# Transformer block: modulated feed-forward, attention, convolution and gated-mixing branches

A Trainium2 kernel in raw Bass, and a series of changes to it. Each change is traced through the code, then its result is given.

The kernel runs one transformer block on 512 tokens of width 1024 as five hand-synchronised instruction queues. Weights arrive in chunks through a ring of four slots; ScalarE writes a high part (`wh`), VectorE the remainder (`wl`, counted by `w_lo`), and TensorE multiplies the high and low parts into PSUM banks. Stages follow one another as feed-forward, attention, convolution, merge and project, with `ada_reduce` on TensorE and `modulation` on VectorE supplying the adaptive shifts, gains and gates through bank 6. Semaphores alone order the queues, and the `ahead` credits give many of them a head start, so that a wait for a count such as `m + 3` means two credits and `m + 1` finished steps.

## The inputs

The reference program's inputs, by name, type and shape:

~~~text
x: float32 [1, 512, 1024]
c: float32 [1, 1024]
w_ada: float32 [1, 1024, 9216]
b_ada: float32 [1, 9216]
norm1_g: float32 [1, 1024]
ffn1_w_gu: float32 [1, 1024, 5632]
ffn1_w_down: float32 [1, 2816, 1024]
norm2_g: float32 [1, 1024]
w_mix_in: float32 [1, 1024, 5120]
b_merge: float32 [1, 2, 1024]
conv_w: float32 [1, 3, 512]
w_conv_out: float32 [1, 512, 1024]
w_attn_out: float32 [1, 512, 1024]
w_out: float32 [1, 1024, 1024]
norm3_g: float32 [1, 1024]
ffn2_w_gu: float32 [1, 1024, 5632]
ffn2_w_down: float32 [1, 2816, 1024]
final_g: float32 [1024]
p_2: float32 [1, 1, 512, 256]
norm_mix_g_2: float32 [1, 1024]
w_in_2: float32 [1, 1024, 7184]
b_f_2: float32 [1, 16]
gmlp_ln_g_2: float32 [1, 1024]
gmlp_ln_b_2: float32 [1, 1024]
gmlp_w_s_2: float32 [1, 8, 128, 128]
gmlp_b_s_2: float32 [1, 8, 128]
w_branch_a_2: float32 [1, 1024, 1024]
w_branch_b_2: float32 [1, 1024, 1024]
w_out_2: float32 [1, 1024, 1024]
norm_ffn_g_2: float32 [1, 1024]
w_up_2: float32 [1, 1024, 5632]
conv_w_2: float32 [1, 3, 5632]
conv_b_2: float32 [1, 5632]
w_down_2: float32 [1, 2816, 1024]
norm_ple_g_2: float32 [1, 1024]
w_ple_2: float32 [1, 256, 1024]
w_ple_gate_2: float32 [1, 1024, 1024]
norm_final_g_2: float32 [1024]
~~~

## The kernel

This version passes the check below. Parts that the changes do not touch are left out, as marked.

~~~python
from contextlib import ExitStack
import concourse.bass as bass
from concourse import mybir
F32 = mybir.dt.float32
F32R = mybir.dt.float32r
ACT = mybir.ActivationFunctionType
ALU = mybir.AluOpType
AX_X = mybir.AxisListType.X
P = 128
S = 512
D = 1024
DT = D // P
DFF = 2816
FT = DFF // P
ST = S // P
HD = 64
AW = 512
AT = AW // P
EPS = 1e-6
NEG = -1e30
Q_SCALE = HD ** -0.5
RING = 4
LEAD = 3
SLOT = 8 * P
FFN_PARTS = [(0, 12, (6, 6)), (12, 10, (5, 5))]
Q_OFF = {3: 0, 2: 512, 0: 896, 1: 1024}
K_OFF = {0: 0, 1: 512, 3: 896, 2: 1024}
PACK = 1280
T_PARTS = [((0,), 0, 512), ((1, 3), 512, 512), ((2,), 1024, 256)]
B_DENSE, B_S, B_T, B_O = 0, 1, 4, 7
# ... lines 31 to 40 left out
def ffn_chunks(base):
    out = []
    for _, tiles, _ in FFN_PARTS:
        out.append((base, base + 2 * tiles))
        base += 2 * tiles + 2 * DT
    return out
def build(nc, a, out):
    AT_ = plan()
    N_CHUNKS = AT_["end"]
    ctx = ExitStack()
    with ctx:
# ... lines 52 to 62 left out
        def sem(name):
            return ctx.enter_context(nc.semaphore(name))
# ... lines 65 to 92 left out
        def rows(n):
            return region + n * row
# ... lines 95 to 156 left out
        def zeros(t):
            return (t["qh"][HD:P, 0:S], t["qh"][0:HD, S:2 * S], t["ql"][HD:P, 0:S], t["ql"][0:HD, S:2 * S],
                    t["vh"][:, :], t["vl"][:, :])
        ps = ctx.enter_context(nc.psum_tensor("ps", [P, 8 * S], F32))
        def bank(b, c0=0, w=S, p0=0, p1=P):
            return ps[p0:p1, b * S + c0:b * S + c0 + w]
        def tile(t, m, w=S):
            if isinstance(m, int):
                return t[:, m * w:(m + 1) * w]
            return t[:, bass.ds(m * w, w)]
        def v_head(t, hh):
            x = hh * (S + HD)
            return t[:, x:x + S].rearrange("p (j c) -> p j c", j=ST)[:, :, 0:HD]
        def v_bank(hh):
            return bank(B_T + 1).rearrange("p (j h d) -> p j h d", j=ST, h=2)[:, :, hh, :]
# ... lines 172 to 174 left out
        VROWS = (120, 120, 100)
# ... lines 176 to 197 left out
        ada0 = sem("ada0")
        ada_ld = [sem(f"ada_ld{r}") for r in range(2)]
        ada_mul, ada_add = sem("ada_mul"), sem("ada_add")
        ada_red = sem("ada_red")
        mods_done = sem("mods_done")
        derived = sem("derived")
        def Sems(tag, names):
            return {n: sem(tag + "_" + n) for n in names.split()}
        F = Sems("ffn", "pre step gate prod hi lo res")
        ORDER = {"ffn1": 0, "ffn2": 1, "ffn3": 2, "merge1": 0, "merge2": 1}
        A = {"att1": Sems("att1", "q_hi q_lo k_hi k_lo vt v_tr v_hi v_lo f s s_free p t t_hi t_lo av o_hi o_lo na e ln sp c"),
             "att2": Sems("att2", "q_hi q_lo k_hi k_lo vt v_tr v_hi v_lo f f_tr f_tok s s_free nm ri p t t_hi t_lo av o_hi o_lo ncm")}
        CV = Sems("conv1", "c v y hi lo init")
        MG = Sems("merge", "sa sb t1 t2 sum hi lo")
        FG = Sems("fgate", "y ny e ln sp cum hi init done")
        G = Sems("gmlp", "stat aggr sd rinv ld0 ld1 ld2 ld3 mask0 mask w_tr w_hi w_lo n1 n2 n3 v_hi v_lo mix z bs a a_hi a_lo")
        PL = Sems("ple", "ld tr hi lo sg t h")
        FN = Sems("final", "ld tr sq sum rms inv y")
        zeroed = sem("zeroed")
        out_done = sem("out_done")
        chunks = {k: ffn_chunks(AT_[k]) for k in ("ffn1", "ffn2", "ffn3")}
        RES_ROUND = {"ffn1": 1, "out1": 2, "ffn2": 3, "out2": 5, "ffn3": 6}
        FFN_NORM = {"ffn1": 0, "ffn2": 2, "ffn3": 4}
        N_VECS, N_SETUP = 18, 10
        vscr = place("vscr", [P, 3 * P], F32, base_addr + 12 * DT * S - 6 * P * 4)
        sneg, cneg, ones_f = (vscr[:, x * P:(x + 1) * P] for x in range(3))
        gmask = place("gmask", [P, P], F32, rows(13) + 1536)
        def ahead(n, *sems):
            return [(x, n) for x in sems]
        CREDITS_PE = ahead(RING, chunk_done) + ahead(1, A["att1"]["av"], A["att2"]["av"], G["mix"])
        CREDITS_ACT = ahead(2, F["gate"], F["hi"], CV["c"], G["z"], PL["sg"]) \
            + ahead(1, MG["sa"], MG["sb"], A["att1"]["p"], A["att2"]["s_free"])
        CREDITS_DVE = ahead(RING, w_lo) + ahead(8, F["step"]) \
            + ahead(2, F["prod"], F["lo"], F["res"]) \
            + ahead(2, h_new, u_ready, CV["v"], G["w_lo"], G["bs"], G["a"], PL["t"]) \
            + ahead(1, ssq_add, MG["t1"], MG["t2"], MG["lo"], A["att1"]["o_lo"], A["att2"]["o_lo"], A["att1"]["s_free"], A["att2"]["p"], A["att2"]["f_tok"], G["v_lo"], G["a_lo"])
        block = ctx.enter_context(nc.Block())
        @block.sync
        def _(sp):
            def load(c, it, src):
                r, kt = c % RING, src.shape[1]
                dst = raw[:, r * SLOT:r * SLOT + kt * P].rearrange("p (k n) -> p k n", n=P)
                sp.wait_ge(w_lo, c + 1 + it)
                sp.sem_inc(slots_taken, 1)
                sp.dma_start(dst, src).then_inc(raw_ld[r], 16)
            def weight(w, k0, kt, col):
                v = w.rearrange("(k p) n -> p k n", p=P)[:, k0:k0 + kt]
                return v[:, :, col:col + P] if isinstance(col, int) else v[:, :, bass.ds(col, P)]
# ... lines 246 to 327 left out
        def _(pe):
# ... lines 329 to 332 left out
            def dense(c, it, b, kt, xh, xl, k0=0, first=True, last=True, ready=None):
                r = c % RING
                pe.wait_ge(w_lo, RING + c + 1 + it)
                for k in range(kt):
                    if ready is not None:
                        pe.wait_ge(ready[0], ready[1] + k + 1)
                    w = slice(r * SLOT + k * P, r * SLOT + (k + 1) * P)
                    x = slice((k0 + k) * S, (k0 + k + 1) * S)
                    mm = mm3(bank(b), wh[:, w], wl[:, w], xh[:, x], xl[:, x], first and k == 0, last and k == kt - 1)
                mm.then_inc(chunk_done, 1)
# ... lines 343 to 353 left out
            def u_at(norm):
                return (u_ready, 2 + 8 * norm)
            def mean_square(q):
                pe.wait_ge(ssq_add, 9 * q + 10)
                pe.matmul(bank(B_O), mean_w[:, :], ssq[:, :], start=True, stop=True).then_inc(ms_done, 1)
            def ffn(f, conv):
                s_, q, n0, r0 = F, RES_ROUND[f], FT * ORDER[f], DT * ORDER[f]
                for part, ((j0, tiles, kts), (gb, db)) in enumerate(zip(FFN_PARTS, chunks[f])):
                    def up(i, s):
                        if conv:
                            pe.wait_ge(s_["step"], 4 * (j0 + s // 2) + 2 * (s % 2) + 2 + 8 * i)
                        else:
                            pe.wait_ge(s_["gate"] if s % 2 == 0 else s_["prod"], n0 + j0 + s // 2 + 1 + 2 * i)
                        dense(gb + s, 4 * i, s, DT, uh, ul)
                    if part == 0:
                        dense_pair(gb, (0, 1), DT, uh, ul, u_at(FFN_NORM[f]))
                        up(0, 2)
                        up(0, 3)
                    with pe.Fori(1 - part, tiles // 2) as i:
                        for s in range(4):
                            up(i, s)
                    if f == "ffn1":
                        ada_reduce(part)
                    if part == 1:
                        pe.wait_ge(s_["res"], 2 + r0 + DT)
                    with pe.Fori(0, DT // 2) as i:
                        for mm in range(2):
                            if part == 0:
                                pe.wait_ge(s_["res"], r0 + mm + 1 + 2 * i)
                            else:
                                pe.wait_ge(h_new, 8 * q + mm + 1 + 2 * i)
                            for x in range(2):
                                k0 = x * kts[0]
                                dense(db + 2 * mm + x, 4 * i, 4 + mm, kts[x], ah, al, k0, x == 0, x == 1,
                                      (s_["lo"], 2 + n0 + j0 + k0) if mm == 0 else None)
            def ada_reduce(group):
                count = 1 if group == 3 else 2
                pe.wait_ge(ada_add, 8 * (2 * group + count))
                for v in range(count):
                    for m in range(DT):
                        x = pe.matmul(bank(6, v * DT + m, 1), ada_acc[:, v * D + m * P:v * D + (m + 1) * P],
                                      one_col[:, :], start=True, stop=True, skip_group_check=True)
                x.then_inc(ada_red, 1)
# ... lines 397 to 425 left out
            def attention(name, t, kind, pairs, norm):
# ... lines 427 to 435 left out
                def body(p, last):
# ... lines 437 to 464 left out
                    if kind == 2:
                        for j in range(ST):
                            mm = pe.transpose(bank(B_T, j * P, P), tmp[:, j * P:(j + 1) * P], ident[:, :])
                        mm.then_inc(A_["f_tr"], 1)
                if kind == 1:
                    dense_pair(nb, (B_DENSE, B_T), DT, uh, ul, u_at(norm))
                else:
                    dense_pair(nb - 1, (B_T + 2, B_DENSE), DT, uh, ul, u_at(norm))
                    dense(nb + 1, 0, B_T, DT, uh, ul)
                head_scores(0, 0)
                with pe.Fori(0, pairs - 1) as p:
                    body(p, False)
                body(pairs - 1, True)
            def merge(name, xa, xb, kt, ready_a, ready_b):
                nb, n0 = AT_[name], DT * ORDER[name]
                def gates(m):
                    for s, free in enumerate((MG["sa"], MG["sb"])):
                        pe.wait_ge(free, m + (n0 + 1))
                        if name == "merge2":
                            pe.wait_ge(G["z"], DT + 1 + s)
                        dense(nb + s, 4 * m, s, DT, uh, ul)
                def branches(m):
                    for s, free, x in ((2, MG["t1"], xa), (3, MG["t2"], xb)):
                        pe.wait_ge(free, m + (n0 + 1))
                        dense(nb + s, 4 * m, s, kt, x[0], x[1])
                gates(0)
                if name == "merge2":
                    mix_group(DT // 4 - 1, 3)
                for sm, v in (ready_a, ready_b):
                    pe.wait_ge(sm, v)
                branches(0)
                with pe.Fori(1, DT) as m:
                    gates(m)
                    branches(m)
            def project(name, xh, xl):
                nb, q, n0 = AT_[name], RES_ROUND[name], DT * ORDER["merge" + name[-1]]
                def tile_of(i, s):
                    pe.wait_ge(h_new, 8 * q + s - 1 + 4 * i)
                    dense(nb + s, 4 * i, 4 + s, DT, xh, xl)
                dense_pair(nb, (4, 5), DT, xh, xl, (MG["lo"], n0 + 1))
                tile_of(0, 2)
                tile_of(0, 3)
                with pe.Fori(1, DT // 4) as i:
                    for s in range(4):
                        tile_of(i, s)
# ... lines 510 to 527 left out
                for m in range(DT):
                    mm = pe.matmul(bank(6, v * DT + m, 1), ada_acc[:, v * D + m * P:v * D + (m + 1) * P],
                                   one_col[:, :], start=True, stop=True, skip_group_check=True)
            mm.then_inc(ada_red, 1)
            ffn("ffn1", False)
            mean_square(1)
            pe.wait_ge(setup_r, 4)
            attention("att1", t1, 1, 4, 1)
            ada_reduce(2)
            nb = AT_["conv1"]
            with pe.Fori(0, AT // 2) as i:
                for s in range(4):
                    pe.wait_ge(CV["c"] if s % 2 == 0 else CV["v"], s // 2 + 1 + 2 * i)
                    dense(nb + s, 4 * i, s, DT, uh, ul)
            pe.wait_ge(CV["c"], 2 + AT)
            pe.wait_ge(CV["v"], 2 + AT)
            merge("merge1", (y1h, y1l), (o1h, o1l), AT, (CV["lo"], AT), (A["att1"]["o_lo"], 1 + 4))
            pe.wait_ge(mods_done, 4)
            ada_reduce(3)
            pe.wait_ge(mods_done, 5)
            project("out1", m1h, m1l)
            mean_square(2)
            ffn("ffn2", False)
            mean_square(3)
            mean_square(4)
            attention("att2", t2, 2, 8, 3)
            nb = AT_["zu"]
            pe.wait_ge(A["att2"]["f_tok"], 1 + 8)
            def gate_group(i, s):
                m = 4 * i + s
                pe.wait_ge(G["z"], m + 1)
                dense(nb + s, 4 * i, s % 2, DT, uh, ul)
                pe.wait_ge(G["mask"], m + 1)
                pe.wait_ge(G["w_lo"], m + 1)
                pe.transpose(bank(4 + s % 2, 0, P), gsm[s][:, 0:P], ident[:, :]).then_inc(G["w_tr"], 1)
            def mix_group(i, s):
                m = 4 * i + s
                pe.wait_ge(G["w_lo"], m + 3)
                pe.wait_ge(G["v_lo"], m + 2)
                pe.wait_ge(G["bs"], m + 1)
                for b in range(ST):
                    v = slice(b * P, (b + 1) * P)
                    w = slice((s % 2) * P, (s % 2 + 1) * P)
                    mm = mm3(bank(2 + s % 2, b * P, P), gvh[:, v], gvl[:, v], gwh[:, w], gwl[:, w], True, True)
                mm.then_inc(G["mix"], 1)
            gate_group(0, 0)
            with pe.Fori(0, DT // 4 - 1) as i:
                for s in range(4):
                    if s < 3:
                        gate_group(i, s + 1)
                    else:
                        gate_group(i + 1, 0)
                    mix_group(i, s)
            for s in range(3):
                gate_group(DT // 4 - 1, s + 1)
                mix_group(DT // 4 - 1, s)
            merge("merge2", (gah, gal), (o2h, o2l), DT, (G["a_lo"], DT + 1), (A["att2"]["o_lo"], 1 + 8))
            project("out2", m2h, m2l)
            mean_square(5)
            ffn("ffn3", True)
            mean_square(6)
            pe.wait_ge(PL["ld"], 16)
            for m in range(2):
                for b in range(ST):
                    mm = pe.transpose(bank(4 + m, b * P, P), ptok[:, b * 256 + m * P:b * 256 + (m + 1) * P], ident[:, :])
                mm.then_inc(PL["tr"], 1)
            nb = AT_["ple"]
            pe.wait_ge(PL["lo"], 2)
            def embed(i, r):
                pe.wait_ge(PL["t"], r + 1 + 2 * i)
                dense(nb + 2 + r, 4 * i, 2 * r + 1, 2, pxh, pxl)
            dense_pair(nb, (0, 2), DT, uh, ul, u_at(5))
# ... lines 600 to 613 left out
        def _(act):
            def split(c, it):
                r = c % RING
                w = slice(r * SLOT, (r + 1) * SLOT)
                act.wait_ge(raw_ld[r], 16 * (c // RING + 1) + 4 * it)
                act.wait_ge(chunk_done, c + 1 + it)
                act.activation(wh[:, w], raw[:, w], ACT.Copy).then_inc(w_hi, 1)
            def done(c, it):
                act.wait_ge(chunk_done, RING + c + 1 + it)
# ... lines 623 to 629 left out
            def norm(q, k, shift):
                if q > 0:
                    root(q)
                with act.Fori(0, DT // 2) as i:
                    for r in range(2):
                        m = 2 * i + r
                        act.wait_ge(norm_t, 8 * k + r + 1 + 2 * i)
                        src = tmp[:, r * S:(r + 1) * S]
                        if shift is None:
                            act.activation(tile(uh, m), src, ACT.Copy).then_inc(norm_hi, 1)
                        else:
                            act.activation(tile(uh, m), src, ACT.Identity, bias=mods[:, bass.ds(2 * i + (shift + r), 1)]).then_inc(norm_hi, 1)
            def ffn(f, conv):
                s_, q, n0, r0 = F, RES_ROUND[f], FT * ORDER[f], DT * ORDER[f]
                for part, ((j0, tiles, kts), (gb, db)) in enumerate(zip(FFN_PARTS, chunks[f])):
                    if not conv:
                        act.preload_act_table(ACT.Silu)
                    else:
                        act.preload_act_table(ACT.Gelu_apprx_tanh)
                    with act.Fori(0, tiles // 2) as i:
                        for r in range(2):
                            c, j = gb + 2 * r, 2 * i + (j0 + r)
                            buf = slice(r * S, (r + 1) * S)
                            split(c + LEAD, 4 * i)
                            done(c, 4 * i)
                            if conv:
                                act.wait_ge(s_["prod"], 1 + n0 + j)
                                act.activation(tmp[:, buf], bank(2 * r), ACT.Identity, bias=cols[:, bass.ds(2 * i + (C_CB + j0 + r), 1)],
                                               scale=cols[:, bass.ds(2 * i + (C_CW2 + j0 + r), 1)]).then_inc(s_["pre"], 1)
                                split(c + 1 + LEAD, 4 * i)
                                done(c + 1, 4 * i)
                                act.activation(sq[:, buf], bank(2 * r + 1), ACT.Identity, bias=cols[:, bass.ds(2 * i + (C_CB + FT + j0 + r), 1)],
                                               scale=cols[:, bass.ds(2 * i + (C_CW2 + FT + j0 + r), 1)]).then_inc(s_["pre"], 1)
                                act.wait_ge(s_["step"], 4 * j + 10)
                                act.activation(tmp[:, buf], tmp[:, buf], ACT.Gelu_apprx_tanh).then_inc(s_["pre"], 1)
                            else:
                                act.wait_ge(s_["prod"], 1 + n0 + j)
                                act.activation(sq[:, buf], bank(2 * r), ACT.Silu).then_inc(s_["gate"], 1)
                                split(c + 1 + LEAD, 4 * i)
                            act.wait_ge(s_["prod"], 3 + n0 + j)
                            act.activation(tile(ah, 2 * i + r), prod[:, buf], ACT.Copy).then_inc(s_["hi"], 1)
                    with act.Fori(0, DT // 2) as i:
                        for r in range(2):
                            for x in range(2):
                                split(db + 2 * r + x + LEAD, 4 * i)
                            if part == 1:
                                square_tile(q, 2 * i + r, r)
            def attention(name, t, kind, pairs):
                A_, nb = A[name], AT_[name]
                def q_hi(c, it, p):
                    done(c, it)
                    act.activation(t["qh"][0:HD, 0:S], bank(B_DENSE, 0, S, 0, HD), ACT.Copy, scale=Q_SCALE)
                    act.activation(t["qh"][HD:P, S:2 * S], bank(B_DENSE, 0, S, HD, P), ACT.Copy, scale=Q_SCALE).then_inc(A_["q_hi"], 1)
                def k_hi(c, it, b=B_DENSE):
                    done(c, it)
                    act.activation(t["kh"][:, :], bank(b), ACT.Copy).then_inc(A_["k_hi"], 1)
                def log_terms(p, hh):
                    x0 = t["x"][:, 0:PACK]
                    act.wait_ge(A_["s"], 2 * p + (hh + 1))
                    act.wait_ge(A_["p"], 2 * p + (hh + 1))
                    act.activation(x0, bank(B_S, 0, PACK), ACT.Abs).then_inc(A_["na"], 1)
                    act.wait_ge(A_["na"], 2 * p + (hh + 1))
                    act.activation(x0, x0, ACT.Exp, scale=-1.0).then_inc(A_["e"], 1)
                    act.wait_ge(A_["e"], 2 * p + (hh + 1))
                    act.activation(x0, x0, ACT.Ln, bias=one_col[:, 0:1]).then_inc(A_["ln"], 1)
                def probabilities(p, hh):
                    pr = hh * PACK
                    if kind == 1:
                        act.wait_ge(A_["s_free"], 2 * p + (hh + 2))
                        act.activation(t["pr"][:, pr:pr + PACK], t["x"][:, 0:PACK], ACT.Exp).then_inc(A_["p"], 1)
                    else:
# ... lines 701 to 768 left out
            def merge(name, mh, bias):
                s_, nb, n0 = MG, AT_[name], DT * ORDER[name]
                act.preload_act_table(ACT.Sigmoid)
                with act.Fori(0, DT) as m:
                    for s, (sg, used) in enumerate(((s_["sa"], s_["t1"]), (s_["sb"], s_["t2"]))):
                        split(nb + s + LEAD, 4 * m)
                        done(nb + s, 4 * m)
                        act.wait_ge(used, m + (n0 + 1))
                        kw = {} if bias is None else {"bias": cols[:, bass.ds(m + (bias + DT * s), 1)]}
                        act.activation(tmp[:, s * S:(s + 1) * S], bank(s), ACT.Sigmoid, **kw).then_inc(sg, 1)
                    split(nb + 2 + LEAD, 4 * m)
                    split(nb + 3 + LEAD, 4 * m)
                    act.wait_ge(s_["sum"], m + (n0 + 1))
                    act.activation(tile(mh, m), sq[:, 0:S], ACT.Copy).then_inc(s_["hi"], 1)
            def project(name):
                nb, q = AT_[name], RES_ROUND[name]
                with act.Fori(0, DT // 4) as i:
                    for s in range(4):
                        split(nb + s + LEAD, 4 * i)
                        square_tile(q, 4 * i + s, s % 2)
# ... lines 789 to 883 left out
        def _(dve):
            def split(c, it):
                r = c % RING
                w = slice(r * SLOT, (r + 1) * SLOT)
                dve.wait_ge(w_hi, c + 1 + it)
                dve.tensor_tensor(wl[:, w], raw[:, w], wh[:, w].bitcast(F32), ALU.subtract).then_inc(w_lo, 1)
            def done(c, it):
                dve.wait_ge(chunk_done, RING + c + 1 + it)
            def clear_sum(q):
                dve.memset(ssq[:, :], 0.0).then_inc(ssq_add, 1)
            def add_square(q, m, r):
                dve.wait_ge(sq_done, m + (8 * q + 1))
                dve.wait_ge(ssq_add, m + (9 * q + 2))
                dve.tensor_tensor(ssq[:, :], ssq[:, :], sq[:, r * S:(r + 1) * S], ALU.add).then_inc(ssq_add, 1)
            def inverse(q):
                dve.wait_ge(rms_done, q + 1)
                dve.reciprocal(inv[:, :], rt[:, :]).then_inc(inv_done, 1)
                dve.wait_ge(inv_done, q + 1)
            def norm(q, k, gain, shift):
                if q > 0:
                    inverse(q)
                with dve.Fori(0, DT // 2) as i:
                    for r in range(2):
                        dve.wait_ge(u_ready, 8 * k + r + 1 + 2 * i)
                        g = gain[0][:, bass.ds(2 * i + (gain[1] + r), 1)]
                        dve.scalar_tensor_tensor(tmp[:, r * S:(r + 1) * S], tile(h, 2 * i + r), g, inv[:, :],
                                                 ALU.mult, ALU.mult).then_inc(norm_t, 1)
                    for r in range(2):
                        m = 2 * i + r
                        dve.wait_ge(norm_hi, 8 * k + r + 1 + 2 * i)
                        src = tmp[:, r * S:(r + 1) * S]
                        if shift is None:
                            dve.tensor_tensor(tile(ul, m), src, tile(uh, m).bitcast(F32), ALU.subtract).then_inc(u_ready, 1)
                        else:
                            dve.scalar_tensor_tensor(tile(ul, m), src, mods[:, bass.ds(2 * i + (shift + r), 1)],
                                                     tile(uh, m).bitcast(F32), ALU.add, ALU.subtract).then_inc(u_ready, 1)
            def modulation(n, v0, count):
                dve.wait_ge(ada_red, n)
                dve.tensor_tensor(mods[:, v0 * DT:(v0 + count) * DT], bank(6, 0, count * DT),
                                  cols[:, C_BADA + v0 * DT:C_BADA + (v0 + count) * DT], ALU.add).then_inc(mods_done, 1)
                dve.wait_ge(mods_done, n)
            def gain_of(l, c_norm, n):
                v = (3 * l + 1) * DT
                dve.scalar_tensor_tensor(gains[:, l * DT:(l + 1) * DT], mods[:, v:v + DT], 1.0, cols[:, c_norm:c_norm + DT],
                                         ALU.add, ALU.mult).then_inc(derived, 1)
                dve.wait_ge(derived, n)
            def half_gate(l, col, n):
                v = (3 * l + 2) * DT
                dve.tensor_scalar(small[:, col:col + DT], mods[:, v:v + DT], 0.5, None, ALU.mult).then_inc(derived, 1)
                dve.wait_ge(derived, n)
# ... lines 934 to 939 left out
            def ffn(f, conv, gate):
                s_, q, n0, r0 = F, RES_ROUND[f], FT * ORDER[f], DT * ORDER[f]
                for part, ((j0, tiles, kts), (gb, db)) in enumerate(zip(FFN_PARTS, chunks[f])):
                    with dve.Fori(0, tiles // 2) as i:
                        for r in range(2):
                            c, j = gb + 2 * r, 2 * i + (j0 + r)
                            buf = slice(r * S, (r + 1) * S)
                            other = bank(2 * r + 1)
                            if conv:
                                for x, acc in enumerate((tmp, sq)):
                                    split(c + x + LEAD, 4 * i)
                                    dve.wait_ge(s_["pre"], 3 * j + (x + 1))
                                    for tap, c_w in ((1, C_CW1), (2, C_CW0)):
                                        if tap == 2:
                                            dve.wait_ge(s_["step"], 4 * j + (2 * x + 9))
                                        part_ = acc[:, r * S + tap:(r + 1) * S]
                                        w_ = cols[:, bass.ds(2 * i + (c_w + x * FT + j0 + r), 1)]
                                        dve.scalar_tensor_tensor(part_, bank(2 * r + x, 0, S - tap), w_, part_,
                                                                 ALU.mult, ALU.add).then_inc(s_["step"], 1)
                                dve.wait_ge(s_["pre"], 3 * j + 3)
                                dve.wait_ge(s_["step"], 4 * j + 12)
                                factors = (tmp[:, buf], sq[:, buf])
                            else:
                                split(c + LEAD, 4 * i)
                                dve.wait_ge(s_["gate"], j + (n0 + 3))
                                done(c + 1, 4 * i)
                                factors = (sq[:, buf], other)
                            dve.wait_ge(s_["lo"], j + (n0 + 1))
                            dve.tensor_tensor(prod[:, buf], factors[0], factors[1], ALU.mult).then_inc(s_["prod"], 1)
                            if not conv:
                                split(c + 1 + LEAD, 4 * i)
                            dve.wait_ge(s_["hi"], j + (n0 + 3))
                            dve.tensor_tensor(tile(al, 2 * i + r), prod[:, buf], tile(ah, 2 * i + r).bitcast(F32),
                                              ALU.subtract).then_inc(s_["lo"], 1)
                    if part == 0 and f == "ffn1":
                        modulation(2, 2, 2)
                        half_gate(0, M_G0, 2)
                    if part == 1:
                        if f == "ffn1":
                            modulation(3, 4, 2)
                            gain_of(1, C_N2, 3)
                        clear_sum(q)
                        dve.wait_ge(s_["res"], 2 + r0 + DT)
                    with dve.Fori(0, DT // 2) as i:
                        for r in range(2):
                            for x in range(2):
                                split(db + 2 * r + x + LEAD, 4 * i)
                            done(db + 2 * r + 1, 4 * i)
                            residual(2 * i + r, 4 + r, gate, s_["res"] if part == 0 else h_new)
                            if part == 1:
                                add_square(q, 2 * i + r, r)
            def attention(name, t, kind, pairs):
                A_, nb = A[name], AT_[name]
                def q_lo(p):
                    dve.wait_ge(A_["q_hi"], p + 1)
                    for hh, (p0, p1) in enumerate(((0, HD), (HD, P))):
                        c_ = slice(hh * S, (hh + 1) * S)
                        x = dve.scalar_tensor_tensor(t["ql"][p0:p1, c_], bank(B_DENSE, 0, S, p0, p1), Q_SCALE,
                                                     t["qh"][p0:p1, c_].bitcast(F32), ALU.mult, ALU.subtract)
                    x.then_inc(A_["q_lo"], 1)
                def k_lo(p, b=B_DENSE):
                    dve.wait_ge(A_["k_hi"], p + 1)
                    dve.tensor_tensor(t["kl"][:, :], bank(b), t["kh"][:, :].bitcast(F32), ALU.subtract).then_inc(A_["k_lo"], 1)
                def forget_row(p, hh):
                    o = onehot[0:64, hh:hh + 1] if isinstance(p, int) else onehot[0:64, bass.ds(2 * p + (2 + hh), 1)]
                    dve.tensor_scalar(ncm[hh][:, :], ncum[:, :].bitcast(F32), o, None, ALU.mult).then_inc(A_["ncm"], 1)
                def forget_sums():
                    dve.wait_ge(FG["ln"], 1)
                    dve.scalar_tensor_tensor(sq[0:16, 0:S], tmp[0:16, 0:S], 0.0, sq[0:16, 0:S], ALU.max, ALU.add).then_inc(FG["sp"], 1)
                    dve.wait_ge(FG["sp"], 1)
                    dve.tensor_tensor_scan(sq[0:16, S:2 * S], sq[0:16, 0:S], sq[0:16, 0:S], 0.0, ALU.add, ALU.max).then_inc(FG["cum"], 1)
                    dve.wait_ge(FG["hi"], 1)
                    dve.tensor_tensor(ncum[32:48, :], sq[0:16, S:2 * S], ncum[0:16, :].bitcast(F32), ALU.subtract).then_inc(FG["done"], 1)
                    dve.wait_ge(FG["done"], 5)
                    for hh in range(2):
                        dve.tensor_scalar(ncm[hh][:, :], ncum[:, :].bitcast(F32), onehot[0:64, hh:hh + 1], None, ALU.mult).then_inc(A_["ncm"], 1)
# ... lines 1016 to 1114 left out
            def merge(name, ml):
                s_, nb, n0 = MG, AT_[name], DT * ORDER[name]
                with dve.Fori(0, DT) as m:
                    split(nb + LEAD, 4 * m)
                    split(nb + 1 + LEAD, 4 * m)
                    split(nb + 2 + LEAD, 4 * m)
                    for x, (gate, out_) in enumerate(((s_["sa"], s_["t1"]), (s_["sb"], s_["t2"]))):
                        if x == 1:
                            split(nb + 3 + LEAD, 4 * m)
                        dve.wait_ge(gate, m + (n0 + 2))
                        done(nb + 2 + x, 4 * m)
                        dve.wait_ge(s_["lo"], m + (n0 + 1))
                        dve.tensor_tensor(sq[:, x * S:(x + 1) * S], tmp[:, x * S:(x + 1) * S], bank(2 + x), ALU.mult).then_inc(out_, 1)
                    dve.wait_ge(s_["t2"], m + (n0 + 2))
                    dve.tensor_tensor(sq[:, 0:S], sq[:, 0:S], sq[:, S:2 * S], ALU.add).then_inc(s_["sum"], 1)
                    dve.wait_ge(s_["hi"], m + (n0 + 1))
                    dve.tensor_tensor(tile(ml, m), sq[:, 0:S], tile(mh_of[name], m).bitcast(F32), ALU.subtract).then_inc(s_["lo"], 1)
            def project(name, gate):
                nb, q = AT_[name], RES_ROUND[name]
                clear_sum(q)
                with dve.Fori(0, DT // 4) as i:
                    for s in range(4):
                        split(nb + s + LEAD, 4 * i)
                        done(nb + s, 4 * i)
                        residual(4 * i + s, 4 + s, gate, h_new)
                        add_square(q, 4 * i + s, s % 2)
# ... lines 1141 to 1159 left out
            for k in range(DT):
                dve.wait_ge(wada_ld[k // 2], 32)
                for v in range(2):
                    acc = ada_acc[:, v * D:(v + 1) * D]
                    w = wada[:, (2 * k + v) * D:(2 * k + v + 1) * D]
                    if k == 0:
                        dve.tensor_scalar(acc, w, cact[:, 0:1], None, ALU.mult).then_inc(ada0, 1)
                    else:
                        dve.wait_ge(ada0, 2 * k + v - 1)
                        dve.scalar_tensor_tensor(acc, w, cact[:, k:k + 1], acc, ALU.mult, ALU.add).then_inc(ada0, 1)
            for c in range(LEAD):
                split(c, 0)
            modulation(1, 0, 2)
            gain_of(0, C_N1, 1)
            norm(0, 0, (gains, 0), 0)
            ffn("ffn1", False, (small, M_G0))
            norm(1, 1, (gains, DT), 3 * DT)
            attention("att1", t1, 1, 4)
            modulation(4, 6, 2)
            gain_of(2, C_N3, 4)
            for r in range(2):
                dve.memset(vcv[:, r * (S + 2):r * (S + 2) + 2], 0.0).then_inc(CV["init"], 1)
            dve.wait_ge(CV["init"], 2)
            nb = AT_["conv1"]
            with dve.Fori(0, AT // 2) as i:
                for r in range(2):
                    v0, y = r * (S + 2), ycv[:, r * S:(r + 1) * S]
                    split(nb + 2 * r + LEAD, 4 * i)
                    split(nb + 2 * r + 1 + LEAD, 4 * i)
                    dve.wait_ge(CV["c"], 2 * i + (r + 3))
                    done(nb + 2 * r + 1, 4 * i)
                    dve.tensor_tensor(vcv[:, v0 + 2:v0 + 2 + S], sq[:, r * S:(r + 1) * S], bank(2 * r + 1), ALU.mult).then_inc(CV["v"], 1)
                    dve.wait_ge(CV["v"], 2 * i + (r + 3))
                    kw = [cols[:, bass.ds(2 * i + (C_KW + x * AT + r), 1)] for x in range(3)]
                    dve.tensor_scalar(y, vcv[:, v0:v0 + S], kw[0], None, ALU.mult).then_inc(CV["y"], 1)
                    for x in (1, 2):
                        dve.wait_ge(CV["y"], 8 * i + (4 * r + x))
                        dve.scalar_tensor_tensor(y, vcv[:, v0 + x:v0 + x + S], kw[x], y, ALU.mult, ALU.add).then_inc(CV["y"], 1)
                    dve.wait_ge(CV["y"], 8 * i + (4 * r + 3))
                    dve.tensor_tensor(y, y, tile(cb1, 2 * i + r), ALU.mult).then_inc(CV["y"], 1)
                    dve.wait_ge(CV["hi"], 2 * i + (r + 1))
                    dve.tensor_tensor(tile(y1l, 2 * i + r), y, tile(y1h, 2 * i + r).bitcast(F32), ALU.subtract).then_inc(CV["lo"], 1)
            merge("merge1", m1l)
            modulation(5, 8, 1)
            half_gate(2, M_G2, 5)
            project("out1", (mods, 5 * DT))
            norm(2, 2, (gains, 2 * DT), 6 * DT)
            ffn("ffn2", False, (small, M_G2))
            inverse(3)
            clear_sum(4)
            for k in range(DT):
                dve.scalar_tensor_tensor(h[:, k * S:(k + 1) * S], h[:, k * S:(k + 1) * S], cols[:, C_FIN + k:C_FIN + k + 1],
                                         inv[:, :], ALU.mult, ALU.mult).then_inc(h_new, 1)
            for k in range(DT):
                add_square(4, k, k % 2)
            norm(4, 3, (cols, C_NMIX), None)
            split(AT_["fgate"] + LEAD, 0)
            dve.memset(ncum[:, :].bitcast(F32), 0.0).then_inc(FG["done"], 1)
            dve.memset(onehot[:, :], 0.0).then_inc(FG["done"], 1)
            dve.wait_ge(FG["done"], 2)
            dve.tensor_copy(onehot[0:16, :], ident[0:16, 0:16]).then_inc(FG["done"], 1)
            dve.tensor_copy(onehot[32:48, :], ident[32:48, 32:48]).then_inc(FG["done"], 1)
            dve.wait_ge(FG["init"], 16)
            done(AT_["fgate"], 0)
            dve.tensor_scalar(tmp[0:16, 0:S], bank(B_T + 2, 0, S, 0, 16), nbf[:, 0:1], -1.0, ALU.add, ALU.mult).then_inc(FG["y"], 1)
            attention("att2", t2, 2, 8)
            dve.wait_ge(G["stat"], 8 * ST)
            for b in range(ST):
                dve.bn_aggr(bnmv[:, 2 * b:2 * b + 2], bnst[:, b * 48:(b + 1) * 48]).then_inc(G["aggr"], 1)
            dve.wait_ge(G["sd"], 1)
            dve.reciprocal(rstd[:, :], rstd[:, :]).then_inc(G["rinv"], 1)
            dve.wait_ge(G["rinv"], 1)
            nb = AT_["zu"]
            v_ = sq[:, 0:S]
            v4 = v_.rearrange("p (b c) -> p b c", b=ST)
            def normal_group(i, s):
                m, ln_g, ln_b = 4 * i + s, gsm[s][:, P:2 * P], gsm[s][:, 2 * P:3 * P]
                dve.wait_ge(G["v_lo"], m + 1)
                for b in range(ST):
                    src = vtok[:, b * D + m * P:b * D + (m + 1) * P] if isinstance(m, int) else vtok[:, bass.ds(m * P + b * D, P)]
                    x = dve.tensor_scalar(sq[:, b * P:(b + 1) * P], src, bnmv[:, 2 * b:2 * b + 1],
                                          rstd[:, b:b + 1], ALU.subtract, ALU.mult)
                x.then_inc(G["n1"], 1)
                dve.wait_ge(G[f"ld{s}"], 64 * i + 64)
                dve.wait_ge(G["n1"], m + 1)
                dve.tensor_tensor(v4, v4, ln_g.unsqueeze(1).to_broadcast([P, ST, P]), ALU.mult).then_inc(G["n2"], 1)
                dve.wait_ge(G["n2"], m + 1)
                dve.tensor_tensor(v4, v4, ln_b.unsqueeze(1).to_broadcast([P, ST, P]), ALU.add).then_inc(G["n3"], 1)
            def group(i, s, last):
                m = 4 * i + s
                dve.wait_ge(G["w_hi"], m + 1)
                w = slice((s % 2) * P, (s % 2 + 1) * P)
                dve.tensor_tensor(gwl[:, w], bank(4 + s % 2, 0, P), gwh[:, w].bitcast(F32), ALU.subtract).then_inc(G["w_lo"], 1)
                dve.wait_ge(G["v_hi"], m + 1)
                dve.tensor_tensor(gvl[:, :], v_, gvh[:, :].bitcast(F32), ALU.subtract).then_inc(G["v_lo"], 1)
                if not last:
                    normal_group(i + (s + 1) // 4, (s + 1) % 4)
                dve.wait_ge(G["mix"], m + 2)
                dve.wait_ge(G["a"], m + 2)
                dve.tensor_tensor(ssq[:, :].rearrange("p (b c) -> p b c", b=ST), bank(2 + s % 2).rearrange("p (b c) -> p b c", b=ST),
                                  gsm[s][:, 3 * P:4 * P].unsqueeze(1).to_broadcast([P, ST, P]), ALU.add).then_inc(G["bs"], 1)
                dve.wait_ge(G["bs"], m + 3)
                dve.wait_ge(G["z"], m + 3)
                dve.wait_ge(G["a_lo"], m + 1)
                dve.tensor_tensor(sq[:, S:2 * S], ssq[:, :], tmp[:, (s % 2) * S:(s % 2 + 1) * S], ALU.mult).then_inc(G["a"], 1)
                split(nb + s + LEAD, 4 * i)
                dve.wait_ge(G["a_hi"], m + 1)
                dve.tensor_tensor(tile(gal, m), sq[:, S:2 * S], tile(gah, m).bitcast(F32), ALU.subtract).then_inc(G["a_lo"], 1)
            normal_group(0, 0)
            with dve.Fori(0, DT // 4 - 1) as i:
# ... lines 1270 to 1384 left out
_INS = ["x", "c", "w_ada", "b_ada", "norm1_g", "ffn1_w_gu", "ffn1_w_down", "norm2_g", "w_mix_in", "b_merge", "conv_w",
# ... lines 1386 to 1389 left out
def kernel(**inputs):
# ... lines 1391 to 1395 left out
    for name in _INS:
        x = np.ascontiguousarray(inputs[name])
        arrays[f"in_{name}"] = x
        aps[name] = nc.dram_tensor(f"in_{name}", x.shape, mybir.dt.from_np(x.dtype), kind="ExternalInput").ap()
    out = nc.dram_tensor("out_y", (1, S, D), F32, kind="ExternalOutput").ap()
# ... lines 1401 to 1404 left out
~~~

## The check

Each version is built for the chip and then run in the instruction-level simulator with its race detector on. The run must end, and the outputs must be finite and agree with the reference within bounds. A version can fail by a data race (a PSUM bank conflict among them), a semaphore race, a deadlock, NaN or inf, wrong values, a read of memory that it has not written, or a refusal by the build. The simulator fills memory that was never written with NaN and refuses most reads of bytes that still belong to an earlier tile.

## Change 1, to the kernel above

~~~diff
--- before.py
+++ after.py
@@ -476,26 +476,15 @@
                     body(p, False)
                 body(pairs - 1, True)
             def merge(name, xa, xb, kt, ready_a, ready_b):
-                nb, n0 = AT_[name], DT * ORDER[name]
-                def gates(m):
-                    for s, free in enumerate((MG["sa"], MG["sb"])):
+                s_, nb, n0 = MG, AT_[name], DT * ORDER[name]
+                with pe.Fori(0, DT) as m:
+                    for s, free in enumerate((s_["sa"], s_["sb"], s_["t1"], s_["t2"])):
                         pe.wait_ge(free, m + (n0 + 1))
-                        if name == "merge2":
-                            pe.wait_ge(G["z"], DT + 1 + s)
-                        dense(nb + s, 4 * m, s, DT, uh, ul)
-                def branches(m):
-                    for s, free, x in ((2, MG["t1"], xa), (3, MG["t2"], xb)):
-                        pe.wait_ge(free, m + (n0 + 1))
-                        dense(nb + s, 4 * m, s, kt, x[0], x[1])
-                gates(0)
-                if name == "merge2":
-                    mix_group(DT // 4 - 1, 3)
-                for sm, v in (ready_a, ready_b):
-                    pe.wait_ge(sm, v)
-                branches(0)
-                with pe.Fori(1, DT) as m:
-                    gates(m)
-                    branches(m)
+                        if s >= 2:
+                            sm, v = ready_a if s == 2 else ready_b
+                            pe.wait_ge(sm, v)
+                        x, k = ((uh, ul), DT) if s < 2 else (xa if s == 2 else xb, kt)
+                        dense(nb + s, 4 * m, s, k, x[0], x[1])
             def project(name, xh, xl):
                 nb, q, n0 = AT_[name], RES_ROUND[name], DT * ORDER["merge" + name[-1]]
                 def tile_of(i, s):
@@ -578,9 +567,11 @@
                     else:
                         gate_group(i + 1, 0)
                     mix_group(i, s)
-            for s in range(3):
-                gate_group(DT // 4 - 1, s + 1)
+            for s in range(4):
+                if s < 3:
+                    gate_group(DT // 4 - 1, s + 1)
                 mix_group(DT // 4 - 1, s)
+            pe.wait_ge(G["z"], 2 + DT)
             merge("merge2", (gah, gal), (o2h, o2l), DT, (G["a_lo"], DT + 1), (A["att2"]["o_lo"], 1 + 8))
             project("out2", m2h, m2l)
             mean_square(5)
~~~

The change folds the tensor queue's `merge` into one loop over four chunks, moves the last `mix_group` ahead of `merge("merge2", ...)`, and waits once for `G["z"]` between them. Two things are to be checked: whether banks 0 to 3 have been read before the first `merge2` pass overwrites them, and whether the last `mix_group` can finish without needing anything that follows the gate chunks now behind it.

`gate_group` fills banks 0 and 1, and `mix_group` fills banks 2 and 3. `G["z"]` has 2 credits and `gate_group` waits for `m + 1` before refilling a bank, so `2 + DT`, which is 10, covers all eight gate results. For banks 2 and 3, chunk `s == 2` waits for `G["a_lo"]` at 9, one credit and eight groups. Each group passes `dve.wait_ge(G["bs"], m + 3)` before its `a_lo` step, and `bs` is raised by the read of `bank(2 + s % 2)`. All four banks have been read, and chunk `s == 3` comes later on the same queue.

The last `mix_group` waits for `G["w_lo"]` at 10, `G["v_lo"]` at 9 and `G["bs"]` at 8, that is 2 + 8, 1 + 8 and 2 + 6. `group` 7 raises the first two before its own wait on `G["mix"]`, and the third needs only groups 0 to 5. None needs a `merge2` chunk. The old `gates(0)` waited for `G["z"]` at 10 with this `mix_group` still behind it. The one `merge2` chunk ahead of that wait fills bank 0, while the eighth gate result lies in bank 1, filled by a `gate_group` already issued, so that count needs nothing later either. The queue runs on.

Verdict: it passes the check.

Result: the version passed the check.

## Change 2, to the kernel above

This one passes the check and is taken as given; a later change starts from it.

~~~diff
--- before.py
+++ after.py
@@ -201,18 +201,18 @@
         ada_red = sem("ada_red")
         mods_done = sem("mods_done")
         derived = sem("derived")
-        def Sems(tag, names):
+        def stage_sems(tag, names):
             return {n: sem(tag + "_" + n) for n in names.split()}
-        F = Sems("ffn", "pre step gate prod hi lo res")
+        F = stage_sems("ffn", "pre step gate prod hi lo res")
         ORDER = {"ffn1": 0, "ffn2": 1, "ffn3": 2, "merge1": 0, "merge2": 1}
-        A = {"att1": Sems("att1", "q_hi q_lo k_hi k_lo vt v_tr v_hi v_lo f s s_free p t t_hi t_lo av o_hi o_lo na e ln sp c"),
-             "att2": Sems("att2", "q_hi q_lo k_hi k_lo vt v_tr v_hi v_lo f f_tr f_tok s s_free nm ri p t t_hi t_lo av o_hi o_lo ncm")}
-        CV = Sems("conv1", "c v y hi lo init")
-        MG = Sems("merge", "sa sb t1 t2 sum hi lo")
-        FG = Sems("fgate", "y ny e ln sp cum hi init done")
-        G = Sems("gmlp", "stat aggr sd rinv ld0 ld1 ld2 ld3 mask0 mask w_tr w_hi w_lo n1 n2 n3 v_hi v_lo mix z bs a a_hi a_lo")
-        PL = Sems("ple", "ld tr hi lo sg t h")
-        FN = Sems("final", "ld tr sq sum rms inv y")
+        A = {"att1": stage_sems("att1", "q_hi q_lo k_hi k_lo vt v_tr v_hi v_lo f s s_free p t t_hi t_lo av o_hi o_lo na e ln sp c"),
+             "att2": stage_sems("att2", "q_hi q_lo k_hi k_lo vt v_tr v_hi v_lo f f_tr f_tok s s_free nm ri p t t_hi t_lo av o_hi o_lo ncm")}
+        CV = stage_sems("conv1", "c v y hi lo init")
+        MG = stage_sems("merge", "sa sb t1 t2 sum hi lo")
+        FG = stage_sems("fgate", "y ny e ln sp cum hi init done")
+        G = stage_sems("gmlp", "stat aggr sd rinv ld0 ld1 ld2 ld3 mask0 mask w_tr w_hi w_lo n1 n2 n3 v_hi v_lo mix z bs a a_hi a_lo")
+        PL = stage_sems("ple", "ld tr hi lo sg t h")
+        FN = stage_sems("final", "ld tr sq sum rms inv y")
         zeroed = sem("zeroed")
         out_done = sem("out_done")
         chunks = {k: ffn_chunks(AT_[k]) for k in ("ffn1", "ffn2", "ffn3")}
@@ -372,8 +372,10 @@
                     with pe.Fori(1 - part, tiles // 2) as i:
                         for s in range(4):
                             up(i, s)
-                    if f == "ffn1":
-                        ada_reduce(part)
+                    if f == "ffn1" and part == 0:
+                        ada_reduce(0)
+                    if f == "ffn2" and part == 0:
+                        ada_reduce(3)
                     if part == 1:
                         pe.wait_ge(s_["res"], 2 + r0 + DT)
                     with pe.Fori(0, DT // 2) as i:
@@ -531,9 +533,9 @@
             mm.then_inc(ada_red, 1)
             ffn("ffn1", False)
             mean_square(1)
+            ada_reduce(1)
             pe.wait_ge(setup_r, 4)
             attention("att1", t1, 1, 4, 1)
-            ada_reduce(2)
             nb = AT_["conv1"]
             with pe.Fori(0, AT // 2) as i:
                 for s in range(4):
@@ -542,11 +544,9 @@
             pe.wait_ge(CV["c"], 2 + AT)
             pe.wait_ge(CV["v"], 2 + AT)
             merge("merge1", (y1h, y1l), (o1h, o1l), AT, (CV["lo"], AT), (A["att1"]["o_lo"], 1 + 4))
-            pe.wait_ge(mods_done, 4)
-            ada_reduce(3)
-            pe.wait_ge(mods_done, 5)
             project("out1", m1h, m1l)
             mean_square(2)
+            ada_reduce(2)
             ffn("ffn2", False)
             mean_square(3)
             mean_square(4)
@@ -678,7 +678,7 @@
                 A_, nb = A[name], AT_[name]
                 def q_hi(c, it, p):
                     done(c, it)
-                    act.activation(t["qh"][0:HD, 0:S], bank(B_DENSE, 0, S, 0, HD), ACT.Copy, scale=Q_SCALE)
+                    act.activation(t["qh"][0:HD, 0:S], bank(B_DENSE, 0, S, 0, HD), ACT.Copy, scale=Q_SCALE).then_inc(A_["q_hi"], 1)
                     act.activation(t["qh"][HD:P, S:2 * S], bank(B_DENSE, 0, S, HD, P), ACT.Copy, scale=Q_SCALE).then_inc(A_["q_hi"], 1)
                 def k_hi(c, it, b=B_DENSE):
                     done(c, it)
@@ -902,6 +902,12 @@
             def norm(q, k, gain, shift):
                 if q > 0:
                     inverse(q)
+                if q == 1:
+                    modulation(3, 4, 2)
+                    gain_of(1, C_N2, 3)
+                if q == 2:
+                    modulation(4, 6, 2)
+                    gain_of(2, C_N3, 4)
                 with dve.Fori(0, DT // 2) as i:
                     for r in range(2):
                         dve.wait_ge(u_ready, 8 * k + r + 1 + 2 * i)
@@ -974,10 +980,10 @@
                     if part == 0 and f == "ffn1":
                         modulation(2, 2, 2)
                         half_gate(0, M_G0, 2)
+                    if part == 0 and f == "ffn2":
+                        modulation(5, 8, 1)
+                        half_gate(2, M_G2, 5)
                     if part == 1:
-                        if f == "ffn1":
-                            modulation(3, 4, 2)
-                            gain_of(1, C_N2, 3)
                         clear_sum(q)
                         dve.wait_ge(s_["res"], 2 + r0 + DT)
                     with dve.Fori(0, DT // 2) as i:
@@ -991,8 +997,8 @@
             def attention(name, t, kind, pairs):
                 A_, nb = A[name], AT_[name]
                 def q_lo(p):
-                    dve.wait_ge(A_["q_hi"], p + 1)
                     for hh, (p0, p1) in enumerate(((0, HD), (HD, P))):
+                        dve.wait_ge(A_["q_hi"], 2 * p + (hh + 1))
                         c_ = slice(hh * S, (hh + 1) * S)
                         x = dve.scalar_tensor_tensor(t["ql"][p0:p1, c_], bank(B_DENSE, 0, S, p0, p1), Q_SCALE,
                                                      t["qh"][p0:p1, c_].bitcast(F32), ALU.mult, ALU.subtract)
@@ -1175,8 +1181,6 @@
             ffn("ffn1", False, (small, M_G0))
             norm(1, 1, (gains, DT), 3 * DT)
             attention("att1", t1, 1, 4)
-            modulation(4, 6, 2)
-            gain_of(2, C_N3, 4)
             for r in range(2):
                 dve.memset(vcv[:, r * (S + 2):r * (S + 2) + 2], 0.0).then_inc(CV["init"], 1)
             dve.wait_ge(CV["init"], 2)
@@ -1200,8 +1204,6 @@
                     dve.wait_ge(CV["hi"], 2 * i + (r + 1))
                     dve.tensor_tensor(tile(y1l, 2 * i + r), y, tile(y1h, 2 * i + r).bitcast(F32), ALU.subtract).then_inc(CV["lo"], 1)
             merge("merge1", m1l)
-            modulation(5, 8, 1)
-            half_gate(2, M_G2, 5)
             project("out1", (mods, 5 * DT))
             norm(2, 2, (gains, 2 * DT), 6 * DT)
             ffn("ffn2", False, (small, M_G2))
~~~

## Change 3, on top of change 2

This one passes the check and is taken as given; later changes start from it.

~~~diff
--- before.py
+++ after.py
@@ -201,18 +201,18 @@
         ada_red = sem("ada_red")
         mods_done = sem("mods_done")
         derived = sem("derived")
-        def stage_sems(tag, names):
+        def Sems(tag, names):
             return {n: sem(tag + "_" + n) for n in names.split()}
-        F = stage_sems("ffn", "pre step gate prod hi lo res")
+        F = Sems("ffn", "pre step gate prod hi lo res")
         ORDER = {"ffn1": 0, "ffn2": 1, "ffn3": 2, "merge1": 0, "merge2": 1}
-        A = {"att1": stage_sems("att1", "q_hi q_lo k_hi k_lo vt v_tr v_hi v_lo f s s_free p t t_hi t_lo av o_hi o_lo na e ln sp c"),
-             "att2": stage_sems("att2", "q_hi q_lo k_hi k_lo vt v_tr v_hi v_lo f f_tr f_tok s s_free nm ri p t t_hi t_lo av o_hi o_lo ncm")}
-        CV = stage_sems("conv1", "c v y hi lo init")
-        MG = stage_sems("merge", "sa sb t1 t2 sum hi lo")
-        FG = stage_sems("fgate", "y ny e ln sp cum hi init done")
-        G = stage_sems("gmlp", "stat aggr sd rinv ld0 ld1 ld2 ld3 mask0 mask w_tr w_hi w_lo n1 n2 n3 v_hi v_lo mix z bs a a_hi a_lo")
-        PL = stage_sems("ple", "ld tr hi lo sg t h")
-        FN = stage_sems("final", "ld tr sq sum rms inv y")
+        A = {"att1": Sems("att1", "q_hi q_lo k_hi k_lo vt v_tr v_hi v_lo f s s_free p t t_hi t_lo av o_hi o_lo na e ln sp c"),
+             "att2": Sems("att2", "q_hi q_lo k_hi k_lo vt v_tr v_hi v_lo f f_tr f_tok s s_free nm ri p t t_hi t_lo av o_hi o_lo ncm")}
+        CV = Sems("conv1", "c v y hi lo init")
+        MG = Sems("merge", "sa sb t1 t2 sum hi lo")
+        FG = Sems("fgate", "y ny e ln sp cum hi init done")
+        G = Sems("gmlp", "stat aggr sd rinv ld0 ld1 ld2 ld3 mask0 mask w_tr w_hi w_lo n1 n2 n3 v_hi v_lo mix z bs a a_hi a_lo")
+        PL = Sems("ple", "ld tr hi lo sg t h")
+        FN = Sems("final", "ld tr sq sum rms inv y")
         zeroed = sem("zeroed")
         out_done = sem("out_done")
         chunks = {k: ffn_chunks(AT_[k]) for k in ("ffn1", "ffn2", "ffn3")}
~~~

## Change 4, on top of change 3

~~~diff
--- before.py
+++ after.py
@@ -578,9 +578,11 @@
                     else:
                         gate_group(i + 1, 0)
                     mix_group(i, s)
-            for s in range(3):
-                gate_group(DT // 4 - 1, s + 1)
+            for s in range(4):
+                if s < 3:
+                    gate_group(DT // 4 - 1, s + 1)
                 mix_group(DT // 4 - 1, s)
+            pe.wait_ge(G["z"], 2 + DT)
             merge("merge2", (gah, gal), (o2h, o2l), DT, (G["a_lo"], DT + 1), (A["att2"]["o_lo"], 1 + 8))
             project("out2", m2h, m2l)
             mean_square(5)
@@ -678,7 +680,7 @@
                 A_, nb = A[name], AT_[name]
                 def q_hi(c, it, p):
                     done(c, it)
-                    act.activation(t["qh"][0:HD, 0:S], bank(B_DENSE, 0, S, 0, HD), ACT.Copy, scale=Q_SCALE).then_inc(A_["q_hi"], 1)
+                    act.activation(t["qh"][0:HD, 0:S], bank(B_DENSE, 0, S, 0, HD), ACT.Copy, scale=Q_SCALE)
                     act.activation(t["qh"][HD:P, S:2 * S], bank(B_DENSE, 0, S, HD, P), ACT.Copy, scale=Q_SCALE).then_inc(A_["q_hi"], 1)
                 def k_hi(c, it, b=B_DENSE):
                     done(c, it)
~~~

The change calls the last `mix_group` in the tail loop as well, adds a tensor-queue wait on `G["z"]` before `merge("merge2", ...)`, and drops the increment on the first activation of `q_hi`. Two things are to be checked: whether the increments of `A_["q_hi"]` reach the counts for which `q_lo` waits, and whether `G["z"]` can reach `2 + DT` before any `merge2` chunk runs.

After the change `q_hi` raises `A_["q_hi"]` once per pair, on its second activation. In the version it starts from, `q_lo` waits inside its head loop with `dve.wait_ge(A_["q_hi"], 2 * p + (hh + 1))`, so for 1 and then 2 in pair 0. In att1 pair 0 brings the count to 1: head 0 passes and head 1 waits for 2, which only pair 1's `q_hi` can supply.

`q_lo` signals once, after the loop, so `A_["q_lo"]` stays 0 and TensorE, which needs `ql` for the scores of head 0, stops. `A_["s"]` has no credit and stays 0. ScalarE stops in `log_terms` at `act.wait_ge(A_["s"], 2 * p + (hh + 1))`, for 1, and pair 1's `q_hi` needs a chunk that TensorE issues after `head_scores(0, 0)`. VectorE waits for ScalarE, ScalarE for TensorE, TensorE for VectorE.

`G["z"]` can reach 2 + 8 = 10: the eight gate chunks stand ahead of the new wait, and `gates` already waits for 9 and 10. A second fault is that `merge` still calls `mix_group(DT // 4 - 1, 3)`, which refills bank 3 without waiting for group 7's read. It lies behind att1, so the deadlock comes first.

Verdict: it deadlocks.

Result: the version deadlocked.

~~~text
DeadlockException: Deadlock detected!
simulate(): machine quiescent with 11 timeline(s) still parked — deadlock:
  Core 0: DVE waits for ACT, ACT waits for PE, PE waits for DVE.
  The program has branches, so an instruction said to be still to come may never run.
  Core 0: DVE is stuck at I-8147 (TensorScalarPtr, kernel.py:1005): att1_q_hi (Sem144) is 1 and must be >= 2. ACT I-6017 (Activation, kernel.py:684) would add 1, but comes 35 instructions after I-5937, where ACT is stuck.
  Core 0: ACT is stuck at I-5937 (EventSemaphore, just before kernel.py:692): att1_s (Sem153) is 0 and must be >= 1. PE I-1906 (Matmult, kernel.py:408) would add 1, but comes 16 instructions after I-1890, where PE is stuck; 3 more instructions would add to it.
[cut]
~~~

## Change 5, on top of change 3

~~~diff
--- before.py
+++ after.py
@@ -1204,6 +1204,8 @@
                     dve.wait_ge(CV["hi"], 2 * i + (r + 1))
                     dve.tensor_tensor(tile(y1l, 2 * i + r), y, tile(y1h, 2 * i + r).bitcast(F32), ALU.subtract).then_inc(CV["lo"], 1)
             merge("merge1", m1l)
+            modulation(5, 8, 1)
+            half_gate(2, M_G2, 5)
             project("out1", (mods, 5 * DT))
             norm(2, 2, (gains, 2 * DT), 6 * DT)
             ffn("ffn2", False, (small, M_G2))
@@ -1217,13 +1219,23 @@
             norm(4, 3, (cols, C_NMIX), None)
             split(AT_["fgate"] + LEAD, 0)
             dve.memset(ncum[:, :].bitcast(F32), 0.0).then_inc(FG["done"], 1)
-            dve.memset(onehot[:, :], 0.0).then_inc(FG["done"], 1)
-            dve.wait_ge(FG["done"], 2)
-            dve.tensor_copy(onehot[0:16, :], ident[0:16, 0:16]).then_inc(FG["done"], 1)
-            dve.tensor_copy(onehot[32:48, :], ident[32:48, 32:48]).then_inc(FG["done"], 1)
             dve.wait_ge(FG["init"], 16)
             done(AT_["fgate"], 0)
             dve.tensor_scalar(tmp[0:16, 0:S], bank(B_T + 2, 0, S, 0, 16), nbf[:, 0:1], -1.0, ALU.add, ALU.mult).then_inc(FG["y"], 1)
+            dve.wait_ge(FG["ln"], 1)
+            dve.scalar_tensor_tensor(sq[0:16, 0:S], tmp[0:16, 0:S], 0.0, sq[0:16, 0:S], ALU.max, ALU.add).then_inc(FG["sp"], 1)
+            dve.wait_ge(FG["sp"], 1)
+            dve.tensor_tensor_scan(sq[0:16, S:2 * S], sq[0:16, 0:S], sq[0:16, 0:S], 0.0, ALU.add, ALU.max).then_inc(FG["cum"], 1)
+            dve.wait_ge(FG["hi"], 1)
+            dve.tensor_tensor(ncum[32:48, :], sq[0:16, S:2 * S], ncum[0:16, :].bitcast(F32), ALU.subtract).then_inc(FG["done"], 1)
+            dve.memset(onehot[:, :], 0.0).then_inc(FG["done"], 1)
+            dve.wait_ge(FG["done"], 3)
+            dve.tensor_copy(onehot[0:16, :], ident[0:16, 0:16]).then_inc(FG["done"], 1)
+            dve.tensor_copy(onehot[32:48, :], ident[32:48, 32:48]).then_inc(FG["done"], 1)
+            dve.wait_ge(FG["done"], 5)
+            for hh in range(2):
+                dve.tensor_scalar(ncm[hh][:, :], ncum[:, :].bitcast(F32), onehot[0:64, hh:hh + 1], None, ALU.mult).then_inc(A["att2"]["ncm"], 1)
+            zeros(t2)
             attention("att2", t2, 2, 8)
             dve.wait_ge(G["stat"], 8 * ST)
             for b in range(ST):
~~~

On the vector queue, the change adds `modulation(5, 8, 1)` and `half_gate(2, M_G2, 5)` before `project("out1", ...)`, and writes the forget-gate sums, `onehot` set-up and first `ncm` products before `attention("att2", ...)`. Two things are to be checked: whether `ada_red` can reach 5 before the vector queue runs `project("out1", ...)`, and whether `FG["done"]` and `A["att2"]["ncm"]` rise only as often as their waits assume.

In the version it starts from, TensorE raises `ada_red` to 3 with `ada_reduce(1)`, before att1. The fourth increment follows `mean_square(2)` and the fifth is inside ffn2, both behind `project("out1", m1h, m1l)` on that queue. The added `modulation(5, 8, 1)` makes VectorE wait for 5 ahead of its own `project`, with the count at 3.

VectorE's last pass of `merge` splits chunks 31 to 34 from `merge1`'s base, so only the first three chunks of `out1` are ready. TensorE's `tile_of(0, 3)` needs the fourth, and `w_lo` is one short; that split is `split(nb + s + LEAD, 4 * i)` in VectorE's `project`, behind the wait. VectorE waits for `ada_red` from TensorE, and TensorE for `w_lo` from VectorE: a deadlock. Behind it is a second fault: `modulation(5, 8, 1)` would raise `mods_done` only to 4 and then wait for 5.

Counted alone, the added forget-gate lines bring `FG["done"]` to 1 after `ncum`, 2 after the subtract, 3 after the `onehot` memset and 5 after the copies, and `ncm` gains two; but `attention` still calls `forget_sums`, which would raise both again. None of them is reached.

Verdict: it deadlocks.

Result: the version deadlocked.

~~~text
DeadlockException: Deadlock detected!
simulate(): machine quiescent with 43 timeline(s) still parked — deadlock:
  core 0 I-10605: parked on SemWait { wait: SyncWait { sync_type: semaphore, id: 134, ant_name: Some("ada_red"), wait_mode: sem_ge_imm, wait_value: Some(4), wait_reg: None }, receive_overhead_ns: 8 }
  core 0 I-2673: parked on DeviceAcquire { device: Engine { engine: PE, component: WAIT_STAGE }, role: OTHER, parts: DeviceParts { mask: 65535, mode: 0 } }
  core 0 I-2673: parked on SemWait { wait: SyncWait { sync_type: semaphore, id: 106, ant_name: Some("w_lo"), wait_mode: sem_ge_imm, wait_value: Some(140), wait_reg: None }, receive_overhead_ns: 29 }
  core 0 I-2674: parked on DeviceAcquire { device: Engine { engine: PE, component: WAIT_STAGE }, role: OTHER, parts: DeviceParts { mask: 65535, mode: 0 } }
[cut]
~~~
